# A change to a kernel

A Trainium2 kernel in raw Bass. Each change is traced through the code before it is run; then its result is given, and at the end why.

## The inputs

From the reference program:

~~~python
D_MODEL = 1024
BATCH = 1
SEQ = 512
DEPTH = 2
GRID_W = 64
CHUNK = 128
Q_BLOCK = 128
D_A = D_MODEL // 2
H_A = 8
HD_A = D_A // H_A
D_B = D_MODEL // 2
HEAD_DIM = 64
H_B = D_B // HEAD_DIM
KV_HEADS = 2
Q_PER_KV = H_B // KV_HEADS
D_KV = KV_HEADS * HEAD_DIM
ROPE_AXIS_DIM = HEAD_DIM // 2
ROPE_THETA = 10000.0
EPS = 1e-6
SPLITS = (D_A, D_A, D_A, D_B, D_KV, D_KV, D_B)
D_IN = sum(SPLITS)
D_MIX = D_A + D_B
DEPTH_2 = 1
N_META = 16
BLOCK = 128
PAD = BLOCK - N_META
SB_HEADS = 8
SB_WIDTH = SB_HEADS * HEAD_DIM
SWA_Q_HEADS = 16
SWA_KV_HEADS = 2
SWA_GROUP = SWA_Q_HEADS // SWA_KV_HEADS
SWA_WIDTH = SWA_Q_HEADS * HEAD_DIM
SWA_KV_WIDTH = SWA_KV_HEADS * HEAD_DIM
WINDOW = 128
RMS_EPS = 1e-6
SPLITS_2 = (SB_WIDTH, SB_WIDTH, SB_WIDTH, SWA_WIDTH, SWA_KV_WIDTH, SWA_KV_WIDTH, SB_WIDTH, SWA_WIDTH, D_MODEL, D_MODEL)
IN_COLS = sum(SPLITS_2)
_drawn_inputs = setup_inputs
def setup_inputs(seed=0):
    out = dict(first_inputs(seed))
    for name, value in second_inputs(seed + 1).items():
        if name != "x":
            out[name + "_2"] = value
    return out
def setup_inputs(seed=0):
    import zlib
    import numpy as np
    out = dict(_drawn_inputs(seed))
    spreads = {}
    factors = {'ln_a_b': 3.499,
     'q_norm_g': 8.0,
     'k_norm_g': 8.0,
     'meta_tokens_2': 4.277,
     'norm_gain_2': 8.0,
     'attn_sinks_2': 8.0,
     'final_norm_gain_2': 2.711}
    for name, (base, spread) in spreads.items():
        noise = np.random.default_rng([zlib.crc32(name.encode()), seed]).standard_normal(out[name].shape)
        drawn = base * np.exp(spread * noise) if base else spread * noise
        out[name] = __import__('jax').numpy.asarray(drawn.astype(out[name].dtype))
    for name, factor in factors.items():
        out[name] = (out[name] * factor).astype(out[name].dtype)
    return out
~~~

## The kernel

This version passes the check below. Parts that the changes do not touch are left out, as marked.

~~~python
import numpy as np
import concourse.bass as bass
from concourse import mybir
from contextlib import ExitStack
F32 = mybir.dt.float32
F32R = mybir.dt.float32r
ALU = mybir.AluOpType
ACT = mybir.ActivationFunctionType
AX = mybir.AxisListType
I32 = mybir.dt.int32
P = 128
SEQ, D = 512, 1024
NT, KT = SEQ // P, D // P
# ... lines 14 to 17 left out
DEPTH = 2
DIN1 = 2816
U_A, V_A, G_A, Q_B, K_B, G_B = 0, 512, 1024, 1536, 2048, 2304
IN_SLABS = [(Q_B, 256), (Q_B + 256, 256), (K_B, 256), (V_A, 256), (V_A + 256, 256),
            (G_B, 256), (G_B + 256, 256), (U_A, 256), (U_A + 256, 256),
            (G_A, 256), (G_A + 256, 128), (G_A + 384, 128)]
HALF_K = (0, 1, 3, 4)
OUT_SLABS = 4
SLABS = len(IN_SLABS) + OUT_SLABS
UNITS_BY_SLAB = [6, 8, 12, 16, 20, 22, 24, 26, 28, 30, 31, 32, 36, 40, 47, 48]
UNITS = 48
CREDIT = 5
FIRST_UNITS = [(0, 0), (0, 1), (1, 0), (1, 1), (0, 2), (0, 3), (1, 2), (1, 3)]
TILE_UNITS = [3, 4, 7, 8]
TILE_AT = {3: 2, 4: 3}
LAST_UNITS = [(2, 0), (2, 1), (3, 0), (3, 1), (2, 2), (3, 2), (2, 3), (3, 3)]
OUT_UNITS = [3, 4, 6, 8]
RING = 2
DIN2 = 6400
META = 16
SB_Q, SB_K, SB_V, SW_Q, SW_K, SB_Z, SW_Z, G_SB, G_SW = 0, 512, 1024, 1536, 2560, 2816, 3328, 4352, 5376
HALF_K2 = (0, 1, 9, 10, 11, 12, 33, 34, 35, 36)
SLABS2 = [("w_in_2", SB_V, 8), ("w_in_2", SB_V + 256, 8)]
SLABS2 += [("w_in_2", SB_K, 8), ("w_in_2", SB_Q, 8), ("w_in_2", SB_Z, 8)]
SLABS2 += [("w_in_2", SB_Q + 256, 8), ("w_in_2", SB_K + 256, 8), ("w_in_2", SB_Z + 256, 8)]
SLABS2 += [("w_in_2", SW_K, 8)]
SLABS2 += [("w_in_2", SW_Q + 256 * i, 8) for i in range(4)] + [("w_in_2", SW_Z + 256 * i, 8) for i in range(4)]
for i in range(4):
    SLABS2 += [("w_in_2", G_SB + 256 * i, 8), ("w_in_2", G_SW + 256 * i, 8),
               ("w_branch_sb_2", 256 * i, 4), ("w_branch_swa_2", 256 * i, 8)]
SLABS2 += [("w_out_2", 256 * i, 8) for i in range(4)]
QK_FIRST = [1, 3, 0, 2]
# ... lines 50 to 58 stand in the diff
DVE_SLABS = [20, 24, 28, 32]
TURNS_AT = [(), (0,), (1, 2), (3, 4), (5, 6), (7, 8), (9,), ()]
GATE_STEPS = [1, 2, 3, 4, 6, 7, 8, 9, 11, 12, 13, 14, 16, 17, 18, 21, 24]
Z_AT = [0, 512, 1024, 896]
Z_WIDTH = [512, 384, 256, 128]
Z_ALL = 1280
def insert_dim(ap, pos, n, step=0):
    dims = [list(d) for d in ap.ap]
    dims.insert(pos, [step, n])
    return bass.AP(ap.tensor, ap.offset, dims)
def rows_to_all(dram, offset, n):
    return bass.AP(dram.tensor, offset, [[0, P], [1, n]])
def build(nc, a, out):
    with ExitStack() as ctx:
        names = {}
        def sem(name):
            names[name] = ctx.enter_context(nc.semaphore(name))
            return names[name]
        at = [(nc.sbuf_base + 63) // 64 * 64]
        def sb(name, shape, dt=F32, offset=None):
            size = 4 * int(np.prod(shape[1:]))
            size = (size + 31) // 32 * 32
            if offset is None:
                offset = at[0]
                at[0] += size
                assert at[0] <= nc.sbuf_usable_end, (name, at[0], nc.sbuf_usable_end)
            t = nc.alloc_sbuf_tensor_at(name, shape, dt, offset=offset)
            return t
        def pad():
            at[0] += (origin - at[0]) % 512
        def region(size):
            at[0] += size
# ... lines 91 to 164 left out
        kmp = sb("kmp", [P, 8, P], F32R)
        wrm = sb("wrm", [P, 2, SEQ], F32R, r_kmp)
        vsb = sb("vsb", [P, NT, 8, P], F32R)
        qsb = sb("qsb", [P, 4, 2, SEQ], F32R)
# ... lines 169 to 188 left out
        tok_start = at[0]
        tokw = sb("tokw", [P, NT, 1280])
        at[0] = tok_start
        pw = sb("pw", [P, 4, 2, 256])
        pwt = sb("pwt", [P, 2, 2, SEQ], F32R)
        assert at[0] <= tok_start + 20 * KB
        tz = sb("tz", [P, 2, SEQ], F32, tok_start + 20 * KB)
        tg = sb("tg", [P, 4, SEQ])
        at[0] = sb_start + 32 * KB
        mg = sb("mg", [P, 2, KT, SEQ], F32R)
        mgf = sb("mgf", [P, SEQ])
        at[0] = sb_start + 32 * KB
        consts_f = sb("consts_f", [P, CONSTS])
        meta_row = sb("meta_row", [META, D])
        junk2 = tg[:].rearrange("p a n -> p (a n)")[:, 0:D]
        def tgz(c):
            return tz[:, c % 2, :]
        def stick_bank(h, b):
            return 4 * (h % 2) + b
        PIECES = [(0, Z_ALL // 2), (Z_ALL // 2, Z_ALL)]
        def scores(h):
            b = stick_bank(h, 0)
            return ps[:, b:b + 3, :].rearrange("p b n -> p (b n)")[:, 0:Z_ALL]
        def piece_of(ap, piece):
            a0, a1 = PIECES[piece]
            return ap[:, a0:a1]
        def meta_keys(ap, h):
            return ap[:, 112 - META * h:240 - META * h]
        def stacked_values(t, part):
            v = vsb[:, t]
            return bass.AP(v.tensor, v.offset + 64 * part, [list(v.ap[0]), [2 * P, 4], [HD if part else 3 * HD, 2], [1, HD]])
# ... lines 220 to 228 stand in the diff
        def inverse_bank(c):
            return ps[:, T_BANK + (9 * c + 9) % 2, :]
        def pair_sums(ap, c):
            return ap[:, 8 * (c % 2):8 * (c % 2) + 8]
        def wide(ap):
            return ap.rearrange("p (k a) n -> p k (a n)", a=2)
        def vn_buffer(t):
            return (t1[:], t2[:], sq[:, 0, :], sq[:, 1, :])[t]
        tri, ones_, ident_r = (consts_r[:, 128 * i:128 * i + 128] for i in range(3))
        mask_sb, mask_sw, mask_sw0 = consts_r[:, 384:512], consts_r[:, 384:640], consts_r[:, 640:784]
        ones_meta, tri_meta = consts_r[:, 784:1024], consts_r[:, 1024:1152]
        ss = small[:, 0:4]
        post_rs, norm_rs, half_mean = small[:, 88:92], small[:, 92:96], small[:, 96:100]
        vn_rs = small[:, 100:104]
        eps_tile, minus_half = small[:, 104:112], small[:, 112:120]
        rs = small[:, 8:48]
        var = small[:, 48:88]
        tmp = small[:, 128:168]
        nmax = small[:, 168:176]
        ssp = small[:, 176:184]
        psum_e, rsum = small[:, 216:232], small[:, 232:240]
        stats = small[:, 184:208].rearrange("p (t s) -> p t s", t=4)
        mv = small[:, 208:216].rearrange("p (t s) -> p t s", t=4)
        ps = ctx.enter_context(nc.psum_tensor("ps", [P, 8, SEQ], F32))
        O_BANK, T_BANK, F_BANK = 3, 4, 6
        x_loaded = [sem(f"x_loaded{t}") for t in range(NT)]
        const_loaded, rope_loaded = sem("const_loaded"), sem("rope_loaded")
        norm_loaded = sem("norm_loaded")
        gain_loaded, head_loaded = sem("gain_loaded"), sem("head_loaded")
        post_loaded = sem("post_loaded")
        ws_loaded = sem("ws_loaded")
# ... lines 260 to 278 left out
        vhi_done = sem("vhi_done")
        v_ready = sem("v_ready")
        vn_scaled, vn_biased, vn_hi, vn_ready = sem("vn_scaled"), sem("vn_biased"), sem("vn_hi"), sem("vn_ready")
        gb_copied = sem("gb_copied")
        zp_done = sem("zp_done")
        z_done = sem("z_done")
        z_copied, z_biased = sem("z_copied"), sem("z_biased")
        s_done = sem("s_done")
        nm_ready = sem("nm_ready")
        exp_done = sem("exp_done")
        sums_inverse, inverse_turned, inverse_used = sem("sums_inverse"), sem("inverse_turned"), sem("inverse_used")
        pv_done = sem("pv_done")
        o_copied, o_read = sem("o_copied"), sem("o_read")
        mixed, ya_hi = sem("mixed"), sem("ya_hi")
        ga_tanh = sem("ga_tanh")
        gb_tanh = sem("gb_tanh")
        gate_ready = sem("gate_ready")
        ug_done = sem("ug_done")
        ya_ready = sem("ya_ready")
        yb_ready = sem("yb_ready")
        sqp_done = sem("sqp_done")
        o_scaled = sem("o_scaled")
        dch = sem("dch")
        ach = sem("ach")
        pch = sem("pch")
        out_done = sem("out_done")
        late_loaded = sem("late_loaded")
        final_loaded = sem("final_loaded")
        meta_loaded = sem("meta_loaded")
        start_done, consts_ready = sem("start_done"), sem("consts_ready")
        mt_done = sem("mt_done")
        hm_ready = sem("hm_ready")
# ... lines 311 to 317 stand in the diff
        z_summed = sem("z_summed")
        w_exp = sem("w_exp")
        w_lo = sem("w_lo")
        sbo_done, sbo_copied, sbo_read = sem("sbo_done"), sem("sbo_copied"), sem("sbo_read")
        ysb_ready = sem("ysb_ready")
        meta_sq, meta_step, meta_root = sem("meta_sq"), sem("meta_step"), sem("meta_root")
        km_masked, kt_done, km_hi, km_lo = sem("km_masked"), sem("kt_done"), sem("km_hi"), sem("km_lo")
        ln_meta, sp_meta, sprm_hi, sprm_lo = sem("ln_meta"), sem("sp_meta"), sem("sprm_hi"), sem("sprm_lo")
        total_step, total_ready, terms_hi_ready = sem("total_step"), sem("total_ready"), sem("terms_hi_ready")
        terms_ready, terms_read = sem("terms_ready"), sem("terms_read")
        meta_summed, meta_z, meta_exp = sem("meta_summed"), sem("meta_z"), sem("meta_exp")
        wrm_lo, metao_done = sem("wrm_lo"), sem("metao_done")
        ymain_done = sem("ymain_done")
        tokw_copied = sem("tokw_copied")
        vw_hi, vw_lo = sem("vw_hi"), sem("vw_lo")
        rope2_done = sem("rope2_done")
        tw_done = sem("tw_done")
        tw_hi, tw_lo = sem("tw_hi"), sem("tw_lo")
        sw_scored = sem("sw_scored")
        max_done, bias_ready = sem("max_done"), sem("bias_ready")
        inv_ready = sem("inv_ready")
        sw_exp = sem("sw_exp")
        pw_ready = sem("pw_ready")
        swo_done, swo_copied, swo_read = sem("swo_done"), sem("swo_copied"), sem("swo_read")
        yw_gated, yw_hi, ysw_ready = sem("yw_gated"), sem("yw_hi"), sem("ysw_ready")
        g_tanh = sem("g_tanh")
        merged = sem("merged")
        sum_ready = sem("sum_ready")
        fin_sq, last_sum, last_ready = sem("fin_sq"), sem("last_sum"), sem("last_ready")
        last_gained = sem("last_gained")
        fin_ready = sem("fin_ready")
        block = ctx.enter_context(nc.Block())
# ... lines 350 to 582 left out
        def _(act):
# ... lines 584 to 791 left out
            def link(ins, n=1):
                sent[0] += n
                ins.then_inc(ach, 1)
                act.wait_ge(ach, sent[0])
            def split2(j):
                s, n = j % RING, SLABS2[j][2]
                act.wait_ge(w_loaded[s], 16 * (DEPTH * SLABS // RING + j // RING + 1))
                act.wait_ge(unit_done, base + (UNITS_BY_SLAB2[j - 2] if j >= 2 else (UNITS_BY_SLAB[14] - UNITS, 0)[j]))
                act.activation(whi[s][:, 0:n, :], raw[s][:, 0:n, :], ACT.Copy).then_inc(whi_done, 1)
            def unit(n):
                act.wait_ge(unit_done, base + n)
            def copy(o, i, scale=1.0):
                return act.activation(o, i, ACT.Copy, scale=scale)
            act.wait_ge(meta_loaded, 16)
            act.activation(junk[0:META, :], meta_row[:], ACT.Square, scale=ROOT, accum_out=small2[0:META, 0:1])\
                .then_inc(meta_sq, 1)
            act.wait_ge(meta_sq, 1)
            transposed_x(DEPTH, 0, 3)
            act.wait_ge(late_loaded, 112)
            split2(2)
            for t in range(NT):
                unit(TILE_UNITS[t] + (t >= 2))
                copy(stacked_values(t, 0), by_pairs(ps[:, t, :])).then_inc(sv_hi, 1)
            split2(3)
            act.preload_act_table_set("natural_log_exp_and_others")
            def gate_terms(c):
                unit(GATE_UNIT[c])
                v = gate_sb[:, c, :]
                link(act.activation(v, ps[:, GATE_BANK[c], :], ACT.Exp, scale=-1.0))
                link(act.activation(v, v, ACT.Ln, bias=1.0))
                act.activation(v, v, ACT.Exp, scale=-1.0).then_inc(z_tanh, 1)
            def qk_parts(i):
# ... lines 824 to 830 stand in the diff
                        for half in range(2):
# ... lines 832 to 838 stand in the diff
                    r = slice(64 * e, 64 * e + 64)
                    last = copy(kmp[r, 4 * n + e:4 * n + 4:2, :], meta_key_columns(n)[r])
                last.then_inc(km_hi, 1)
            qk_parts(1)
            qk_parts(3)
            split2(4)
            qk_parts(0)
            meta_keys_hi(0)
            qk_parts(2)
            split2(5)
            def stick_terms(h):
                v = sp_[:, h % 2, :]
                act.wait_ge(z_made, h + 1)
                if h >= 2:
                    act.wait_ge(w_lo, h - 1)
                link(act.activation(v, scores(h), ACT.Abs))
                link(act.activation(v, v, ACT.Exp, scale=-1.0))
                for n in range(2):
                    act.activation(piece_of(v, n), piece_of(v, n), ACT.Ln, bias=1.0).then_inc(ln_done, 1)
            def terms_hi(h):
                for n in range(2):
                    act.wait_ge(sp_done, 2 * h + n + 1)
                    copy(piece_of(spr[:, 0, :], n), piece_of(sp_[:, h % 2, :], n)).then_inc(sp_hi, 1)
            def copy_low_part(h):
                d, other = (slice(64 * e, 64 * e + 64) for e in (h % 2, 1 - h % 2))
                act.wait_ge(sbo_done, h + 1)
                copy(ymain[d, h // 2, :], ps[other, stick_bank(h, 2), :]).then_inc(sbo_copied, 1)
            stick_terms(0)
            terms_hi(0)
            gate_terms(0)
            gate_terms(1)
            split2(6)
            for h in range(8):
                act.wait_ge(z_summed, h + 1)
                act.wait_ge(sp_lo, h + 1)
                act.wait_ge(total_ready, h + 1)
                act.activation(sp_[:, h % 2, :], scores(h), ACT.Exp).then_inc(w_exp, 1)
# ... lines 876 to 892 stand in the diff
            act.activation(spm[:], spm[:], ACT.Ln, bias=1.0).then_inc(ln_meta, 1)
            act.wait_ge(sp_meta, 1)
            copy(sprm[:, 0, :], spm[:]).then_inc(sprm_hi, 1)
            act.wait_ge(sbo_done, 8)
            for i in range(2):
                unit(24 + 2 * i + 2)
                copy(tokw[:, 2 * i:2 * i + 2, 1024:1280],
                     ps[:, i, :].rearrange("p (t n) -> p t n", t=2)).then_inc(tokw_copied, 1)
            copy_low_part(7)
            unit(29)
            copy(tokm[:, 0, :], ps[0:META, 2, 0:256]).then_inc(tokw_copied, 1)
            act.wait_ge(meta_z, 1)
            act.activation(spm[:], spm[:], ACT.Exp).then_inc(meta_exp, 1)
            split2(10)
            act.wait_ge(tokw_copied, 3)
            copy(vwm[:, :, 0:64], tokm[:, 0, 128:256].rearrange("p (g d) -> p g d", g=2), 0.5)
            copy(vw[:, :, :, 0:64], tokw[:, :, 1152:1280].rearrange("p t (g d) -> p t g d", g=2), 0.5)\
                .then_inc(vw_hi, 1)
            for half in range(2):
                split2(11 + 2 * half)
                for t in range(NT):
                    unit(29 + 8 * half + 4 + t + 1)
                    copy(tokw[:, t, 512 * half:512 * half + 512], ps[:, t, :]).then_inc(tokw_copied, 1)
                split2(12 + 2 * half)
            def tokens_transposed_hi(p):
                i = (p + 8) % 10
                act.wait_ge(tw_done, p + 1)
                b = ps[:, 4 + p % 2, :]
                if i < 8:
                    copy(qw[0:64, 2 * i, :], b[0:64], HD ** -0.5)
                    copy(qw[64:128, 2 * i + 1, :], b[64:128], HD ** -0.5).then_inc(tw_hi, 1)
                else:
                    cols = slice(META, META + SEQ) if i == 8 else slice(0, META)
                    for g in range(2):
                        for half in range(2):
                            last = copy(kw[64 * half:64 * half + 64, 0, g, cols],
                                        b[64 * g:64 * g + 64, 0:SEQ if i == 8 else META])
                    last.then_inc(tw_hi, 1)
            for c in range(8):
                unit(45 + c + 1)
                if c >= 2:
                    act.wait_ge(gate_done, 4 + c - 1)
# ... lines 935 to 948 left out
            def window_exp(w):
# ... lines 950 to 955 left out
                for i in (2 * w, 2 * w + 1):
                    m = 4 * (i % 4)
                    for e in range(2):
                        last = act.activation(pw[:, i % 4, e, 0:nk], ps[:, i % 4, 256 * e:256 * e + nk], ACT.Exp,
                                              bias=small2[:, 32 + m + e:32 + m + e + 1],
                                              accum_out=small2[:, 64 + m + e:64 + m + e + 1])
                    last.then_inc(sw_exp, 1)
# ... lines 963 to 967 left out
            def other_half(w):
# ... lines 969 to 971 left out
                for e in range(2):
                    r, o = slice(64 * e, 64 * e + 64), slice(64 - 64 * e, 128 - 64 * e)
                    last = copy(other_part[r, w % 2], ps[o, 6, :].rearrange("p (c e n) -> p c e n", c=2, e=2)[:, :, e, :])
                last.then_inc(swo_copied, 1)
# ... lines 976 to 1029 left out
        def _(dve):
# ... lines 1031 to 1073 left out
            with dve.Fori(0, DEPTH) as l:
# ... lines 1075 to 1086 left out
                for i in range(2):
                    gain = insert_dim(qk_gain[:, i, :], 1, NT)
                    dve.tensor_tensor(rope_g[:, i, 0], rope[:, 0], gain, ALU.mult)
                    for half in range(2):
                        o, sn = by_half(rope_g[:, i, 1])[:, :, :, half, :], by_half(rope[:, 1])[:, :, :, half, :]
                        last = dve.tensor_tensor(o, sn, by_half(gain)[:, :, :, 1 - half, :], ALU.mult)
                link(last)
                heads = lambda ap: ap.rearrange("p (h d) -> p h d", d=HD)
                def turned(i):
# ... lines 1096 to 1109 left out
                    else:
                        v = tok[:, :, 512:640].rearrange("p t (h d) -> p t h d", h=2)
                        v1, v2 = (ap[:].rearrange("p (t h d) -> p t h d", t=4, h=2) for ap in (t1, t2))
                        for h in range(2):
                            for half in range(2):
                                part = lambda ap, a: by_half(ap[:, :, h, :])[:, :, :, a, :]
                                dve.tensor_tensor(part(v2, half), part(v, 1 - half),
# ... lines 1117 to 1124 left out
                def transposed_low(j):
# ... lines 1126 to 1131 left out
                    else:
                        dve.wait_ge(thi_done, l * 46 + 14)
                        for g in range(2):
                            for half in range(2):
                                last = dve.tensor_tensor(kll[64 * half:64 * half + 64, g, :], b[64 * g:64 * g + 64],
                                                         khh[64 * g:64 * g + 64, g, :].bitcast(F32), ALU.subtract)
                        last.then_inc(tlo_done, 1)
# ... lines 1139 to 1167 left out
                for lo, hi in ((v_hi_lo[:, :, :, 64:128], v_hi_lo[:, :, :, 0:64]),
                               (v_lo_hi[:, :, :, 0:64], v_lo_hi[:, :, :, 64:128])):
                    last = dve.tensor_tensor(lo, tok[:, :, 640:768].rearrange("p t (g d) -> p t g d", g=2),
                                             hi.bitcast(F32), ALU.subtract)
                last.then_inc(v_ready, 1)
                for t in range(NT):
                    last = dve.bn_aggr(mv[:, t, :], stats[:, t, :])
                last.then_inc(vn_moments, 1)
# ... lines 1176 to 1262 left out
                for h in range(9):
                    if h == 0:
                        row_max(0, 3)
                    elif h < 8:
# ... lines 1267 to 1338 left out
                return parts(link, hi, lo, src)
            def low(lo, src, hi, scale=None):
                if scale is None:
                    return dve.tensor_tensor(lo, src, hi.bitcast(F32), ALU.subtract)
                return dve.scalar_tensor_tensor(lo, src, scale, hi.bitcast(F32), ALU.mult, ALU.subtract)
            dve.wait_ge(meta_root, 1)
            dve.tensor_scalar(meta_row[:], meta_row[:], small2[0:META, 1:2], None, ALU.mult).then_inc(start_done, 1)
            transposed_x(DEPTH, 0, 3)
            dve.wait_ge(late_loaded, 112)
            dve.tensor_copy(rows_of[:], consts_f[:, CONSTS - 8:])
            dve.tensor_copy(consts_r[:], consts_f[:, 0:CONSTS - 8]).then_inc(consts_ready, 1)
            dve.wait_ge(mt_done, 1)
            mm = mgf[:, 0:P].rearrange("p (k n) -> p k n", k=KT)
            link(dve.tensor_tensor(mm, ps[:, 6, 0:P].rearrange("p (k n) -> p k n", k=KT),
                                   insert_dim(pre_gain[:], 2, META), ALU.mult))
            mm = insert_dim(mm, 2, 8)
            link(dve.tensor_copy(hm[:, 0], mm))
            dve.tensor_tensor(hm[:, 1], mm, hm[:, 0].bitcast(F32), ALU.subtract).then_inc(hm_ready, 1)
            for t in range(NT):
                dve.wait_ge(sv_hi, t + 1)
                low(stacked_values(t, 1), by_pairs(ps[:, t, :]), stacked_values(t, 0)).then_inc(sv_lo, 1)
            def masked(o, i, h0, n):
                return dve.tensor_tensor(o.rearrange("p (h d) -> p h d", d=HD), i.rearrange("p (h d) -> p h d", d=HD),
                                         insert_dim(rows_of[:, h0:h0 + n], 2, HD), ALU.mult)
            dve.wait_ge(unit_done, base + 10)
            own_rows = sp_[:, 0, 0:SEQ]
            link(masked(own_rows, ps[:, 6, :], 0, 8))
            vsm_of = lambda part: vsm[:, part].rearrange("p c n -> p (c n)")
            split(vsm_of(0), vsm_of(1), own_rows).then_inc(sv_lo, 1)
            def stick_gate(c):
                dve.wait_ge(z_tanh, c + 1)
                dve.scalar_tensor_tensor(gate_sb[:, c, :], gate_sb[:, c, :], 2.0, ps[:, GATE_BANK[c], :], ALU.mult,
# ... lines 1371 to 1378 stand in the diff
                        for half in range(2):
                            last = low(qsb[64 * half:64 * half + 64, slot, 1, :], ps[r, f, :], qsb[r, slot, 0, :],
                                       HD ** -0.5)
                    else:
                        last = low(ksb[o, slot, :], ps[r, f, :], ksb[r, slot, :])
                last.then_inc(qk_lo, 1)
            def meta_keys_masked(n):
                dve.wait_ge(unit_done, base + (13, 20)[n])
                masked(yb2[:, 256 * n:256 * n + 256], meta_key_tokens(n), 4 * n, 4).then_inc(km_masked, 1)
            def meta_keys_lo(n):
                dve.wait_ge(km_hi, n + 1)
                for e in range(2):
                    r, o = slice(64 * e, 64 * e + 64), slice(64 - 64 * e, 128 - 64 * e)
                    mine = slice(4 * n + e, 4 * n + 4, 2)
                    last = low(kmp[o, mine, :], meta_key_columns(n)[r], kmp[r, mine, :])
                last.then_inc(km_lo, 1)
            def slab2_low(j):
                dve.wait_ge(whi_done, DEPTH * SLABS + j + 1)
                dve.wait_ge(slab_split, DEPTH * SLABS + RING + j)
                low(wlo[j % RING][:], raw[j % RING][:], whi[j % RING][:]).then_inc(slab_split, 1)
            qk_parts(1)
            qk_parts(3)
            meta_keys_masked(0)
            qk_parts(0)
            meta_keys_lo(0)
            qk_parts(2)
            def sb_read(h):
                d = slice(64 * (h % 2), 64 * (h % 2) + 64)
                c = h // 2
                dve.wait_ge(sbo_copied, h + 1)
                dve.tensor_tensor(ymain[d, c, :], ps[d, stick_bank(h, 2), :], ymain[d, c, :], ALU.add).then_inc(sbo_read, 1)
            def stick_softplus(h):
                for n in range(2):
                    v = piece_of(sp_[:, h % 2, :], n)
                    dve.wait_ge(ln_done, 2 * h + n + 1)
                    dve.scalar_tensor_tensor(v, piece_of(scores(h), n), 0.0, v, ALU.max, ALU.add).then_inc(sp_done, 1)
            def terms_lo(h):
                for n in range(2):
                    dve.wait_ge(sp_hi, 2 * h + n + 1)
                    last = low(piece_of(spr[:, 1, :], n), piece_of(sp_[:, h % 2, :], n), piece_of(spr[:, 0, :], n))
                last.then_inc(sp_lo, 1)
            stick_softplus(0)
            terms_lo(0)
            stick_gate(0)
            stick_gate(1)
            slab2_low(6)
            for h in range(8):
                v = sp_[:, h % 2, :]
                dve.wait_ge(w_exp, h + 1)
                link(dve.tensor_copy(wr[:, 0, :], v))
                low(wr[:, 1, :], v, wr[:, 0, :]).then_inc(w_lo, 1)
# ... lines 1430 to 1435 stand in the diff
                        stick_gate(h - 2)
                else:
                    zm = ps[:, META_BANK, :]
                    dve.wait_ge(ln_meta, 1)
                    dve.scalar_tensor_tensor(spm[:], zm, 0.0, spm[:], ALU.max, ALU.add).then_inc(sp_meta, 1)
# ... lines 1441 to 1448 stand in the diff
                    dve.wait_ge(sprm_lo, 1)
                    dve.tensor_tensor(spm[:], ps[:, SUM_BANK, :], zraw[:], ALU.add).then_inc(meta_z, 1)
                if h == 1:
                    meta_keys_lo(1)
            dve.wait_ge(meta_exp, 1)
            split(wrm[:, 0, :], wrm[:, 1, :], spm[:]).then_inc(wrm_lo, 1)
            def stick_out(c):
                dve.wait_ge(metao_done, c + 1)
                dve.wait_ge(gate_done, c + 1)
                dve.wait_ge(sbo_read, 8)
                link(dve.tensor_tensor(yb2[:], ps[:, 4 + c, :], ymain[:, c, :], ALU.add))
                link(dve.scalar_tensor_tensor(yb2[:], yb2[:], 0.5, gate_sb[:, c, :], ALU.mult, ALU.mult))
                split(ysb[:, 0, c, :], ysb[:, 1, c, :], yb2[:]).then_inc(ysb_ready, 1)
                dve.wait_ge(ysb_ready, c + 1)
            dve.wait_ge(vw_hi, 1)
            for g in range(2):
                d = slice(1152 + 64 * g, 1216 + 64 * g)
                low(vwm[:, g, 64:128], tokm[:, 0, 128 + 64 * g:192 + 64 * g], vwm[:, g, 0:64], 0.5)
                last = low(vw[:, :, g, 64:128], tokw[:, :, d], vw[:, :, g, 0:64], 0.5)
            last.then_inc(vw_lo, 1)
            def rotate(v, cs, sn, rows, sem_):
                nh = v.shape[1] // HD
                by_head = lambda ap: ap.rearrange("p (h d) -> p h d", d=HD)
                halves = lambda ap: ap.rearrange("p (h a f) -> p h a f", a=2, f=32)
                a1, a2 = rot1[0:rows, 0:nh * HD], rot2[0:rows, 0:nh * HD]
                for half in range(2):
                    dve.tensor_tensor(halves(a2)[:, :, half, :], halves(v)[:, :, 1 - half, :],
                                      insert_dim(sn[:, 32 * half:32 * half + 32], 1, nh), ALU.mult)
                link(dve.tensor_tensor(by_head(a1), by_head(v), insert_dim(cs, 1, nh), ALU.mult))
                link(dve.tensor_tensor(v, a1, a2, ALU.add))
            dve.wait_ge(tokw_copied, 3)
# ... lines 1480 to 1493 left out
            def tokens_transposed_lo(p):
# ... lines 1495 to 1500 left out
                else:
                    cols = slice(META, META + SEQ) if i == 8 else slice(0, META)
                    for g in range(2):
                        for half in range(2):
                            last = low(kw[64 * half:64 * half + 64, 1, g, cols],
                                       b[64 * g:64 * g + 64, 0:SEQ if i == 8 else META],
                                       kw[64 * g:64 * g + 64, 0, g, cols])
                    last.then_inc(tw_lo, 1)
            for c in range(8):
                dve.wait_ge(z_tanh, 4 + c + 1)
                dve.scalar_tensor_tensor(gate_sw[:, c, :], tgz(c), 1.0, ps[:, 6 + c % 2, :], ALU.add, ALU.mult)\
                   .then_inc(gate_done, 1)
# ... lines 1513 to 1519 left out
            def window_out(w):
# ... lines 1521 to 1523 left out
                for e in range(2):
                    r = slice(64 * e, 64 * e + 64)
                    o = ps[r, 6, :].rearrange("p (c e n) -> p c e n", c=2, e=2)[:, :, e, :]
                    last = dve.tensor_tensor(yw[r, w % 2], o, other_part[r, w % 2], ALU.add)
                last.then_inc(swo_read, 1)
# ... lines 1529 to 1613 left out
        def _(pe):
            def product(out_ap, lhi, llo, rhi, rlo, n, first=True, last=True):
                for k in range(n):
                    pe.matmul(out_ap, lhsT=lhi(k), rhs=rhi(k), start=first and k == 0, stop=False, skip_group_check=True)
                    pe.matmul(out_ap, lhsT=lhi(k), rhs=rlo(k), start=False, stop=False, skip_group_check=True)
                    m = pe.matmul(out_ap, lhsT=llo(k), rhs=rhi(k), start=False, stop=last and k == n - 1,
                                  skip_group_check=True)
# ... lines 1621 to 1639 left out
            with pe.Fori(0, DEPTH) as l:
# ... lines 1641 to 1646 left out
                def by_token_half(i, half, t):
# ... lines 1648 to 1650 left out
                    for at_ in (0, 2):
                        if (i, t) == (0, 0):
                            pe.wait_ge(*((slab_split, l * SLABS + RING + 1) if at_ else (first_low, l + 1)))
                        m = product(ps[:, t, :], lambda k: hhi[:, 4 * half + at_ + k, t * P:t * P + P],
                                    lambda k: hlo[:, 4 * half + at_ + k, t * P:t * P + P], lambda k: hi[:, at_ + k, :],
                                    lambda k: lo[:, at_ + k, :], 2, first=half == 0 and at_ == 0,
                                    last=half == 1 and at_ == 2)
                    m.then_inc(unit_done, 1)
                def by_column(i, col, bank, part=None):
                    s = i % RING
                    ks = range(KT) if part is None else range(4 * part, 4 * part + 4)
# ... lines 1662 to 1666 left out
                    if part != 0:
# ... lines 1668 to 1738 left out
                for h in range(9):
                    if h == 0:
                        score(0, 3)
                    if h:
# ... lines 1743 to 1750 left out
                        for k in range(NT):
                            for part in range(2):
                                m = pe.matmul(ps[:, O_BANK, :], lhsT=v[:, k, g, :], rhs=pt[:, part, k, :],
                                              start=k == 0 and part == 0, stop=k == NT - 1 and part == 1)
# ... lines 1755 to 1757 left out
                    if h < 8:
                        i = 7 + h // 2 if h < 6 else 4 + h
                        col = P * (h % 2) if h < 6 else 0
                        for part in range(2):
                            for t in (2 * part, 2 * part + 1):
# ... lines 1763 to 1772 left out
                            if part == 0:
# ... lines 1774 to 1779 left out
                            if part and h < 7:
                                for t in range(3):
                                    score(h + 1, t)
                            by_column(i, col, F_BANK + h % 2, part)
# ... lines 1784 to 1787 left out
                for i, t, piece in halves_of_two + [(i, t, None) for i, t in whole]:
# ... lines 1789 to 1793 left out
                    elif t == 0:
# ... lines 1795 to 1806 left out
                    for n in range(4) if piece is None else (2 * piece, 2 * piece + 1):
# ... lines 1808 to 1810 left out
                        m = product(o, lambda _: yh[:, tt], lambda _: yl[:, tt], lambda _: hi[:, n, :],
                                    lambda _: lo[:, n, :], 1, first=i % 2 == 0 and n == 0, last=i % 2 == 1 and n == 3)
# ... lines 1813 to 1820 left out
            def tokens_half(j, half, t):
# ... lines 1822 to 1824 left out
                for at_ in (0, 2):
                    if (j, t) == (0, 0):
                        pe.wait_ge(*((slab_split, DEPTH * SLABS + RING + 1) if at_ else (first_low, DEPTH + 1)))
                    m = product(ps[:, t, :], lambda k: hhi[:, 4 * half + at_ + k, tt],
                                lambda k: hlo[:, 4 * half + at_ + k, tt], lambda k: hi[:, at_ + k, :],
                                lambda k: lo[:, at_ + k, :], 2, first=half == 0 and at_ == 0, last=half == 1 and at_ == 2)
                m.then_inc(unit_done, 1)
            def meta_values(j):
                hi, lo = wide(whi[j % RING]), wide(wlo[j % RING])
                rows = lambda part, k: hm[:, part, 4 * j + k, :, :].rearrange("p a n -> p (a n)")
                product(ps[:, 6, :], lambda k: rows(0, k), lambda k: rows(1, k), lambda k: hi[:, k, :],
                        lambda k: lo[:, k, :], 4, first=j == 0, last=j == 1).then_inc(unit_done, 1)
            def meta_tokens(j, out_ap, copies=8):
                s = j % RING
                rows = lambda part, k: hm[:, part, k, 0:copies, :].rearrange("p a n -> p (a n)")
# ... lines 1840 to 1851 left out
                if (j, t) == (0, 3):
                    pe.wait_ge(start_done, 1)
                    for k in range(KT):
                        m = pe.matmul(ps[:, 6, META * k:META * k + META], lhsT=meta_row[:, k * P:k * P + P],
                                      rhs=ident[0:META, 0:META], is_transpose=True)
                    m.then_inc(mt_done, 1)
                tokens_half(j, j, t)
                if t == 3:
                    if j == 0:
                        pe.wait_ge(hm_ready, 1)
                    meta_values(j)
            def qk_unit(i):
                c = i // 2
                slab2_here(QK_SLAB[i])
                if i == 2:
                    pe.wait_ge(sv_lo, 5)
                elif i >= 4:
                    pe.wait_ge(w_exp, i - 3)
                columns(QK_SLAB[i], c % 2, ps[:, QK_BANK[i], :]).then_inc(unit_done, 1)
            def meta_keys_turned(n):
                pe.wait_ge(km_masked, n + 1)
                for c in range(2):
                    m = pe.matmul(meta_key_columns(n)[:, c, :], lhsT=yb2[:, 256 * n + P * c:256 * n + P * c + P],
                                  rhs=ident[:], is_transpose=True)
                m.then_inc(kt_done, 1)
            def gate_unit(c):
                slab2_here(4 + 3 * (c // 2))
                pe.wait_ge(*[(qk_lo, 3), (qk_lo, 3), (w_exp, 5), (w_exp, 6)][c])
                columns(4 + 3 * (c // 2), c % 2, ps[:, GATE_BANK[c], :]).then_inc(unit_done, 1)
            def z_cols(h, j, frm):
                at_ = Z_AT[j] % SEQ
# ... lines 1883 to 1897 stand in the diff
                        pe.wait_ge(consts_ready, 1)
                    pe.matmul(z_cols(h, j, j)[:, 0:P], lhsT=ident_r, rhs=mask_sb, start=False, stop=False,
# ... lines 1900 to 1909 stand in the diff
                    terms = lambda j: spr[:, part, Z_AT[j]:Z_AT[j] + Z_WIDTH[j]]
                    for to in range(NT):
                        for j in range(NT - 1, to - 1, -1):
                            m = pe.matmul(z_cols(h, to, j), lhsT=tri if to == j else ones_, rhs=terms(j), start=False,
                                          stop=part == 1 and j == to, skip_group_check=True)
                m.then_inc(z_summed, 1)
            def stick_meta_sums(h):
                pe.wait_ge(terms_ready, h + 1)
                for part in range(2):
                    m = pe.matmul(ps[:, SUM_BANK, :], lhsT=meta_keys(ones_meta, h), rhs=meta_terms[:, part, :],
                                  start=h == 0 and part == 0, stop=False, skip_group_check=True)
                m.then_inc(terms_read, 1)
            def stick_values(h):
                pe.wait_ge(w_lo, h + 1)
                for j in range(NT):
                    for part in range(2):
                        m = pe.matmul(ps[:, stick_bank(h, 2), P * j:], lhsT=vsb[:, j, h, :],
                                      rhs=wr[:, part, Z_AT[j]:Z_AT[j] + Z_WIDTH[j]], start=j == 0 and part == 0,
                                      stop=j == NT - 1 and part == 1, skip_group_check=True)
                m.then_inc(sbo_done, 1)
            qk_unit(1)
            qk_unit(3)
            pe.wait_ge(sv_lo, 4)
            meta_tokens(2, meta_key_tokens(0))
            qk_unit(0)
            meta_keys_turned(0)
            qk_unit(2)
            stick_scores(0)
            gate_unit(0)
            gate_unit(1)
            for h in range(8):
                stick_sums(h)
# ... lines 1942 to 1950 left out
                if h >= 6:
# ... lines 1952 to 1956 left out
                    if h == 7:
                        pe.wait_ge(sbo_read, 7)
# ... lines 1959 to 1964 left out
            for part in range(2):
                m = pe.matmul(ps[:, SUM_BANK, :], lhsT=tri_meta, rhs=sprm[:, part, :], start=False, stop=part == 1,
                              skip_group_check=True)
# ... lines 1968 to 1997 left out
            for c in range(8):
# ... lines 1999 to 2002 left out
                else:
                    pe.wait_ge(gate_done, 4 + c - 1)
# ... lines 2005 to 2007 left out
            def window_scores(w):
# ... lines 2009 to 2012 left out
                for i in (2 * w, 2 * w + 1):
# ... lines 2014 to 2016 left out
                    for e in range(2):
                        pe.matmul(b[:, e, :], lhsT=ident_r, rhs=mask_sw if n else mask_sw0, start=True, stop=False)
                        q = qw[:, 2 * (i % 8) + e, P * n:P * n + P]
                        for part in range(2):
                            m = pe.matmul(b[:, e, :], lhsT=q, rhs=kw[:, part, u // 2, at_key:at_key + nk],
                                          start=False, stop=part == 1)
# ... lines 2023 to 2038 left out
            def window_values(w):
# ... lines 2040 to 2047 left out
                for part in range(2):
                    pe.matmul(o, lhsT=before, rhs=pwt[0:rows, part, 0, :], start=part == 0, stop=False)
                for part in range(2):
                    m = pe.matmul(o, lhsT=own, rhs=pwt[:, part, 1, :], start=False, stop=part == 1)
                m.then_inc(swo_done, 1)
            def merge_gate(i, k):
# ... lines 2054 to 2058 left out
                m = product(ps[:, 7, :], lambda _: whi[s][:, k, cc], lambda _: wlo[s][:, k, cc],
                            lambda _: hhi[:, k, :], lambda _: hlo[:, k, :], 1, first=k == 0, last=k == KT - 1)
# ... lines 2061 to 2064 left out
            pe.wait_ge(gate_done, 12)
# ... lines 2066 to 2080 left out
            for g in range(4):
                for k in range(0 if g else 2, 4):
                    j = 17 + 4 * g + k
                    slab2_here(j)
                    for e in range(2):
# ... lines 2086 to 2091 left out
                        elif g:
                            pe.wait_ge(merged, c - 1)
                        elif k == 2:
# ... lines 2095 to 2102 left out
                        elif k == 2:
# ... lines 2104 to 2107 left out
            for i, t in [(i, t) for i in range(2) for t in range(NT)] + LAST_UNITS:
# ... lines 2109 to 2115 left out
                for n in range(4):
# ... lines 2117 to 2119 left out
                    m = product(o, lambda _: mg[:, 0, c, tt], lambda _: mg[:, 1, c, tt], lambda _: hi[:, n, :],
                                lambda _: lo[:, n, :], 1, first=c == 0, last=c == KT - 1)
# ... lines 2122 to 2175 left out
~~~

## The check

Each version is built for the chip and then run in the instruction-level simulator with its race detector on. The run must end, and the outputs must be finite and agree with the reference within bounds. A version can fail by a data race, a semaphore race, a deadlock, NaN or inf, wrong values, a read of memory that it has not written, or a refusal by the build. The simulator fills memory that was never written with NaN and refuses most reads of bytes that still belong to an earlier tile. The race detector takes semaphore waits and drains, with what follows from them, as order. Queue order serves between TensorE's matmuls and transposes, except in the row-tile case below; on another engine it does not order a compute instruction's write after an earlier compute instruction's read, whatever the distance. It also counts as data races, when nothing orders them, two engines on one PSUM bank and 32-partition quadrant, reads included; two matmuls from different row tiles of one tiling mode into one bank and quadrant; and two Pool instructions in which different Q7 cores both read or both write the same 16 partitions, the cores being counted from each operand's start partition. A wait on an engine's compute instruction covers its earlier compute instructions. Most reads of SBUF or PSUM bytes last written under another tensor's name are refused, padding included.

## Change 1, to the kernel above

~~~diff
--- before.py
+++ after.py
@@ -50,9 +50,9 @@
 QK_UNIT = [14, 11, 15, 12, 18, 19, 21, 22]
 QK_PLACE = [2, 0, 3, 1, 4, 5, 6, 7]
 QK_SLAB = [3, 2, 3, 2, 5, 6, 5, 6]
-QK_BANK = [4, 5, 6, 7, 0, 4, 0, 4]
+QK_BANK = [4, 5, 6, 7, 1, 5, 1, 5]
 GATE_UNIT = [16, 17, 23, 24]
-GATE_BANK = [4, 5, 0, 4]
+GATE_BANK = [4, 5, 1, 5]
 SUM_BANK, META_BANK = 3, 7
 UNITS_BY_SLAB2 = [7, 10, 13, 15, 17, 21, 22, 24, 29, 33, 37, 41, 45] + [47 + 2 * i for i in range(20)] + \
                  [89, 93, 100, 101]
@@ -220,9 +220,9 @@
         def by_pairs(ap):
             return ap.rearrange("p (c e d) -> p c e d", c=4, e=2)
         def meta_key_tokens(n):
-            return ps[:, (SUM_BANK, 5)[n], 0:256]
+            return ps[:, (SUM_BANK, 4)[n], 0:256]
         def meta_key_columns(n):
-            b = ps[:, (SUM_BANK, 5)[n], 256:512]
+            b = ps[:, (SUM_BANK, 4)[n], 256:512]
             return b.rearrange("p (c n) -> p c n", c=2)
         def turn_bank(n):
             return ps[:, T_BANK + (n + n // 8 + 1) % 2, :]
@@ -311,7 +311,7 @@
         sv_hi, sv_lo = sem("sv_hi"), sem("sv_lo")
         z_tanh, gate_done = sem("z_tanh"), sem("gate_done")
         qk_hi, qk_lo = sem("qk_hi"), sem("qk_lo")
-        z_made, z_scored, zraw_copied = sem("z_made"), sem("z_scored"), sem("zraw_copied")
+        z_made, zraw_copied = sem("z_made"), sem("zraw_copied")
         ln_done = sem("ln_done")
         sp_done = sem("sp_done")
         sp_hi, sp_lo = sem("sp_hi"), sem("sp_lo")
@@ -824,7 +824,7 @@
                 c, f = i // 2, QK_BANK[i]
                 unit(QK_UNIT[i])
                 if c >= 2:
-                    act.wait_ge(z_scored, 2 * (c - 1))
+                    act.wait_ge(z_made, 2 * (c - 1))
                 for e in range(2):
                     r = slice(64 * e, 64 * e + 64)
                     if i % 2 == 0:
@@ -832,7 +832,7 @@
                             last = copy(qsb[64 * half:64 * half + 64, 2 * (c % 2) + e, 0, :], ps[r, f, :], HD ** -0.5)
                     else:
                         last = copy(ksb[r, 2 * (c % 2) + e, :], ps[r, f, :])
-                last.then_inc(qk_hi, 1)
+                    last.then_inc(qk_hi, 1)
             def meta_keys_hi(n):
                 act.wait_ge(kt_done, n + 1)
                 for e in range(2):
@@ -876,17 +876,17 @@
                 if h < 7:
                     stick_terms(h + 1)
                     terms_hi(h + 1)
+                    if h < 4:
+                        qk_parts(4 + h)
                     if h in (4, 5):
                         gate_terms(h - 2)
                     copy_low_part(h)
-                    if h < 4:
-                        qk_parts(4 + h)
                     if h == 1:
                         meta_keys_hi(1)
                 if h in (2, 3, 5):
                     split2({2: 7, 3: 8, 5: 9}[h])
             zm = ps[:, META_BANK, :]
-            act.wait_ge(z_scored, 8)
+            act.wait_ge(z_made, 8)
             copy(zraw[:], zm).then_inc(zraw_copied, 1)
             link(act.activation(spm[:], zm, ACT.Abs))
             link(act.activation(spm[:], spm[:], ACT.Exp, scale=-1.0))
@@ -1371,8 +1371,8 @@
                                          ALU.mult).then_inc(gate_done, 1)
             def qk_parts(i):
                 c, f = i // 2, QK_BANK[i]
-                dve.wait_ge(qk_hi, QK_PLACE[i] + 1)
                 for e in range(2):
+                    dve.wait_ge(qk_hi, 2 * QK_PLACE[i] + e + 1)
                     slot = 2 * (c % 2) + e
                     r, o = slice(64 * e, 64 * e + 64), slice(64 - 64 * e, 128 - 64 * e)
                     if i % 2 == 0:
@@ -1430,6 +1430,8 @@
                 if h < 7:
                     stick_softplus(h + 1)
                     terms_lo(h + 1)
+                    if h < 4:
+                        qk_parts(4 + h)
                     if h == 1:
                         meta_keys_masked(1)
                     if h in (4, 5):
@@ -1441,8 +1443,6 @@
                     dve.wait_ge(sprm_hi, 1)
                     low(sprm[:, 1, :], spm[:], sprm[:, 0, :]).then_inc(sprm_lo, 1)
                 sb_read(h)
-                if h < 4:
-                    qk_parts(4 + h)
                 if h == 7:
                     dve.wait_ge(meta_summed, 1)
                     dve.wait_ge(zraw_copied, 1)
@@ -1883,15 +1883,22 @@
                 return ps[:, stick_bank(h, Z_AT[j] // SEQ), at_ + P * (frm - j):at_ + Z_WIDTH[j]]
             def stick_scores(h):
                 slot = 2 * ((h // 2) % 2) + h % 2
-                pe.wait_ge(qk_lo, (3, 4, 5, 6, 7, 8, 8, 8)[h])
+                pe.wait_ge(qk_lo, (3, 4, 4, 4, 6, 6, 8, 8)[h])
                 pe.wait_ge(km_lo, 1 if h < 3 else 2)
-                if h in (1, 6, 7):
-                    pe.wait_ge(gate_done, {1: 2, 6: 3, 7: 4}[h])
-                if h >= 2:
-                    pe.wait_ge(sbo_read, h - 1)
-                elif h == 0:
+                if h == 0:
                     pe.wait_ge(sv_lo, 4)
-                for j in range(NT):
+                for part in range(2):
+                    pe.matmul(ps[:, META_BANK, :], lhsT=kmp[:, h, :], rhs=qsb[:, slot, part, :],
+                              start=h == 0 and part == 0, stop=False, skip_group_check=True)
+                if h == 1:
+                    pe.wait_ge(gate_done, 2)
+                for j in (0, 2, 1, 3):
+                    if j == 2 and h >= 2:
+                        pe.wait_ge(sbo_read, h - 1)
+                    if j == 1 and 2 <= h < 6:
+                        pe.wait_ge(qk_lo, 3 + h)
+                    if j == 1 and h >= 6:
+                        pe.wait_ge(gate_done, h - 3)
                     k, q = ksb[:, slot, P * j:P * j + P], qsb[:, slot, :, P * j:]
                     pe.matmul(z_cols(h, j, j), lhsT=k, rhs=q[:, 0], start=j < 3, stop=False, skip_group_check=True)
                     if (h, j) == (0, 0):
@@ -1900,10 +1907,6 @@
                               skip_group_check=True)
                     m = pe.matmul(z_cols(h, j, j), lhsT=k, rhs=q[:, 1], start=False, stop=True, skip_group_check=True)
                 m.then_inc(z_made, 1)
-                for part in range(2):
-                    m = pe.matmul(ps[:, META_BANK, :], lhsT=kmp[:, h, :], rhs=qsb[:, slot, part, :],
-                                  start=h == 0 and part == 0, stop=False, skip_group_check=True)
-                m.then_inc(z_scored, 1)
             def stick_sums(h):
                 pe.wait_ge(sp_lo, h + 1)
                 for part in range(2):
~~~

### Trace

1. The diff, hunk by hunk.
- QK_BANK for units 4 to 7 goes from 0,4,0,4 to 1,5,1,5. GATE_BANK for gates 2 and 3 goes to 1,5.
- meta_key_tokens(1) and meta_key_columns(1) move from bank 5 to bank 4.
- Semaphore z_scored is removed.
- ACT qk_parts waits z_made instead, and qk_hi now counts twice per unit, once per e.
- The ACT loop runs qk_parts(4+h) before gate_terms and copy_low_part. The zraw copy waits z_made 8.
- DVE qk_parts waits qk_hi per e.
- The DVE loop runs qk_parts(4+h) after terms_lo(h+1), before meta_keys_masked(1) and sb_read(h).
- PE stick_scores has new qk_lo values, meta matmuls first, block order 0,2,1,3, and the sbo_read, qk_lo and gate_done waits moved inside.

2. Bank map. `stick_bank(h, b)` is 4*(h%2)+b. With Z_AT 0,512,1024,896, block 0 fills the first bank (512 columns), block 1 fills the second in columns 0:384, block 2 fills the third in 0:256, and block 3 fills the second in 384:512. Even heads own banks 0,1,2 and odd heads 4,5,6. Bank 3 is SUM_BANK, bank 7 META_BANK, and stick_values reuses bank 2 or 6.

3. Does order 0,2,1,3 break accumulation? `start=j < 3` clears the bits of one 2 KiB bank. Block 1 starts bank 1 and block 3, with start False, follows it into 384:512 with clear bits, so it overwrites. Blocks 0 and 2 have their own banks. The `(h, j) == (0, 0)` wait on consts_ready still precedes the first mask matmul; the meta matmuls before it use only kmp and qsb. The values come out as before.

4. Who guards the first bank now that `sbo_read` waits only at j == 2? Take h=2: block 0 writes bank 0 after qk_lo 4 and km_lo 1 only. Head 0's scores were read there by the ACT exp. The old code made scores(2) wait sbo_read 1, which needs stick_values(0) earlier on the PE queue. stick_values(0) carries `pe.wait_ge(w_lo, 1)`, and DVE reaches w_lo only after w_exp 1. So the PE has already seen the exp complete, and the softplus reads of DVE lie before it. Middle trip h=4: values(2) waited w_lo 3. Last trip h=7: values(5) waited w_lo 6, head 5's exp. Each closes through w_lo.

5. Third bank: head h-2's output in bank 2 or 6 is read by copy_low_part and sb_read. At j == 2, sbo_read h-1 covers head h-2, and sb_read itself waits sbo_copied. For h=1, bank 6 held unit 2, covered by qk_lo 4.

6. Second bank, by units. qk_unit(4) waits w_exp 1 and writes bank 1 after head 0's exp. qk_unit(5) waits w_exp 2, bank 5, head 1. Units 6 and 7 wait 3 and 4, heads 2 and 3. The readers end at qk_lo 5,6,7,8. stick_scores waits `3 + h` at j == 1: h=2 gives 5, h=3 gives 6, h=4 gives 7, h=5 gives 8. All match. Gates 2 and 3 wait w_exp 5 and 6; scores 6 and 7 wait gate_done 3 and 4 before block 1. Block 3 comes after block 1.

7. Are the data in the slots? Heads 0 and 1 use units 0 and 1. The order 1,3,0,2 gives qk_lo 3 for unit 0. Heads 2 and 3 need units 2 and 3, qk_lo 4; heads 4 and 5 need 6; heads 6 and 7 need 8. The tuple (3,4,4,4,6,6,8,8) covers them all.

8. Head 1: gates 0 and 1 sit in banks 4 and 5. `if h == 1` waits gate_done 2 ahead of the block loop. The meta matmuls before it touch only bank 7.

9. Meta matmuls first at h=0: bank 7 held unit 3, whose DVE read gives qk_lo 2, and 3 is awaited. kmp heads 0 to 3 are complete at km_lo 1; heads 3 on wait 2. The start on h==0 part 0 is kept. Head 0's sv_lo 4 wait remains before the score banks 0 to 2.

10. Overwriting slots: ACT qk_parts(4) waits z_made 2. Heads 0 and 1 read qsb, ksb and, for META_BANK, qsb, all before the z_made increment. Matmuls complete in program order, so z_made now covers the meta reads. For i=6,7 the wait is 4, heads 2 and 3. DVE writes the low parts after qk_hi, hence after the same wait. The zraw copy with z_made 8 likewise follows all 16 meta matmuls.

11. Does the split qk_hi put ACT and DVE in one quadrant? ACT e=1 reads ps partitions 64:128 while DVE e=0 reads `ps[r, f, :]` with r=0:64. The Trainium skill's PSUM page puts collisions at bank × 32-partition quadrant, and says different quadrants of one bank are clean. In SBUF, e selects the slot, so ACT writes slot 1 or 3 while DVE uses slot 0 or 2. Counts: unit 1 gives 1,2; unit 3 gives 3,4; unit 0 gives 5,6; unit 2 gives 7,8; unit 7 gives 15,16. DVE waits 2*PLACE+e+1, the same numbers. Per e, both halves precede the increment.

12. Bank 4 for meta_key_tokens(1): its unit 20 follows unit 19, qk_unit(5), which waited w_exp 2, so head 1's bank 4 is free. Readers DVE masked, ACT km_hi and DVE km_lo end at km_lo 2, which scores(3) awaits before block 0. Unit 5 occupies bank 5 meanwhile, so the bank 4 start does not clear it.

13. Deadlock? DVE at h=1 runs terms_lo(2), qk_parts(5), masked(1), sb_read(1). qk_parts(5) needs ACT, which needs unit 19 and z_made 2. Unit 19 precedes the km_masked 2 wait of meta_keys_turned(1), since its tokens are unit 20. ACT reaches qk_parts(5) after terms_hi(2), with no wait on sbo_done 2. Whether PE issues values(h) before or after qk_unit(4+h) is left out (1942 to 1950). Either order works: values need w_lo h+1, given before the moved call, and qk_unit needs w_exp h+1. scores(h+2) needs qk_lo 5+h, and both engines give it in iteration h. The slabs for units 4 to 7 are 5 and 6, both split before the loop. Slab 7's split waits unit 21, issued in iteration 2 with only w_exp 3 needed.

14. No printed use of z_scored remains. The unprinted lines are untouched by the diff, so a leftover is not indicated.

15. The riskiest new access is block 0 of scores(h) written without sbo_read; the `w_lo` wait in stick_values(h-2) closes it. The next is ACT and DVE sharing a bank, closed by the row slices. No fault was found on the printed lines, so the forecast is a pass, with the omitted PE loop order as the remaining uncertainty.

Verdict before the run: it passes the check (chance of passing: 88 in 100).

### Result

The version passed the check. It also gave the right result on a Trainium2 chip.

## Why change 1 passed

A near version failed with a data race:

~~~text
PsumBankConflict: PSUM bank conflict (core 0): Activation READ(ps) and the earlier PE WRITE(ps) both use PSUM bank 5, partitions 0-31, and nothing orders them: the earlier instruction is PE instruction #2817 and engine Activation is only synchronized with PE instructions through #2797.
Prior Instruction I-6342 :  PE Matmult out=[dt.float32@ps_set+2560:[[4096, 128], [1, 256]]] in=[dt.float32r@wlo0_55_set+1536:[[2048, 128], [1, 256]], dt.float32r@hm_98_set+768:[[2048, 128], [1, 128]]] start_tensor_calc=False stop_tensor_calc=False tile_size=(128, 128) tile_position=(0, 0) 
[cut]
~~~

From that version to this one:

~~~diff
--- before.py
+++ after.py
@@ -221,7 +221,7 @@
             return ap.rearrange("p (c e d) -> p c e d", c=4, e=2)
         def meta_key_tokens(n):
-            return ps[:, (SUM_BANK, 5)[n], 0:256]
+            return ps[:, (SUM_BANK, 4)[n], 0:256]
         def meta_key_columns(n):
-            b = ps[:, (SUM_BANK, 5)[n], 256:512]
+            b = ps[:, (SUM_BANK, 4)[n], 256:512]
             return b.rearrange("p (c n) -> p c n", c=2)
         def turn_bank(n):
~~~

The riskiest place is where the second meta key product goes once units 5 and 7 use bank 5. `meta_key_tokens(1)` now takes `(SUM_BANK, 4)[n]`. In the near version it took bank 5. The message gives a PE write at `ps_set+2560` (5 × 512, so bank 5, column 0), 256 columns wide, with `hm` as an operand: the meta key product. Activation was ordered only through PE #2797, while the write was #2817. The Activation read is likely `qk_parts(5)`, which waits unit 19, whereas the meta product is unit 20; the message does not name that read's tile.

In bank 4 the product meets no pending reader. `qk_unit(5)` waits `w_exp` 2 before unit 19, and head 1's exp is its scores' last reader. Apart from the turned columns that `meta_keys_turned(1)` writes beside the product, bank 4 is next written by `stick_scores(3)`, which waits `km_lo` 2, after the masked, high and low reads.

The deciding rule is that two engines on one bank and quadrant need an order. It comes from the check and the message, and the Trainium skill's PSUM page says the same collision is a hardware error. The near version on a chip: not run.

The trace in hindsight. The forecast was right. Step 12 decided it: it places the meta product in bank 4 after head 1's exp and keeps unit 5 alone in bank 5, which is the separation the near version lacks. It argues from accumulation bits there and does not name the Activation read as the danger, yet the placement it verifies is the right one. Steps 4, 12 and 13 rest partly on the PE loop order that is left out, and step 14 on unprinted lines for `z_scored`. The pass settles, for the checker, the doubts on loop order and on a leftover `z_scored`; the correct chip result supports it for that run.

To carry over. When score or projection units move to other PSUM banks, list every other product placed by a literal bank number and check that its write waits for the last reader of the bank's new tenant.
